# A change to a kernel

A Trainium2 kernel in raw Bass. Each change is traced through the code before it is run; then its result is given, and at the end why.

## The inputs

From the reference program:

~~~python
D_MODEL = 1024
BATCH = 1
SEQ = 512
DEPTH = 1
DEC_BATCH = 8
DEC_SEQ = 8
PAST_LEN = 1024
PAGE_SIZE = 128
N_META = 16
HA = 4
DQK = 64
DVA = 128
HB = 4
DKB = 128
DVB = 128
CONV_W = 4
CHUNK = 64
QA_W = HA * 2 * DQK
KA_W = HA * 2 * DQK
VA_W = HA * DVA
CONV_DIM = HB * DKB * 2 + HB * DVB
Z_W = HB * DVB
PROJ_W = QA_W + KA_W + VA_W + CONV_DIM + Z_W + 2 * HB
MIX_W = HA * DVA + HB * DVB
HP = 8
NK = 128
N_EXPERTS = NK * NK
DPK = 256
PEER_TOPK = 16
PEER_BLOCK = 128
Q_BLOCK = 128
EPS = 1e-6
kernel_name = 'hymba_diffattn_gdn_peer_step'
_drawn_inputs = setup_inputs
def setup_inputs(seed: int = 0) -> dict:
    key = jax.random.key(seed)
    ks = jax.random.split(key, 32)
    f32 = jnp.float32
    def nrm(k, shape, s):
        return jax.random.normal(k, shape, f32) * s
    n_pages = PAST_LEN // PAGE_SIZE
    n_used = DEC_BATCH * n_pages
    n_pool = n_used + (n_used + 3) // 4
    page_table = jax.random.permutation(ks[6], n_pool)[:n_used].reshape(DEC_BATCH, n_pages).astype(jnp.int32)
    a_log = jnp.log(jax.random.uniform(ks[16], (DEPTH, HB), f32, 1.0, 16.0))
    dt = jnp.exp(jax.random.uniform(ks[17], (DEPTH, HB), f32, math.log(1e-3), math.log(1e-1)))
    dt_bias = dt + jnp.log(-jnp.expm1(-dt))
    return {
        'x_prompt': nrm(ks[0], (BATCH, SEQ, D_MODEL), 1.0),
        'x_sample': nrm(ks[1], (DEC_BATCH, DEC_SEQ, D_MODEL), 1.0),
        'cache_k': nrm(ks[2], (DEPTH, n_pool, PAGE_SIZE, HA, 2 * DQK), 1.0),
        'cache_v': nrm(ks[3], (DEPTH, n_pool, PAGE_SIZE, HA, DVA), 1.0),
        'state_ssm': nrm(ks[4], (DEPTH, DEC_BATCH, HB, DVB, DKB), 0.1),
        'state_conv': nrm(ks[5], (DEPTH, DEC_BATCH, CONV_W - 1, CONV_DIM), 1.0),
        'page_table': page_table,
        'meta_tokens': nrm(ks[7], (N_META, D_MODEL), 1.0),
        'norm1': 1.0 + nrm(ks[8], (DEPTH, D_MODEL), 0.05),
        'w_in': nrm(ks[9], (DEPTH, D_MODEL, PROJ_W), D_MODEL ** -0.5),
        'conv_w': nrm(ks[10], (DEPTH, CONV_W, CONV_DIM), CONV_W ** -0.5),
        'q_norm': 1.0 + nrm(ks[11], (DEPTH, DQK), 0.05),
        'k_norm': 1.0 + nrm(ks[12], (DEPTH, DQK), 0.05),
        'lam_q1': nrm(ks[13], (DEPTH, DQK), 0.1),
        'lam_k1': nrm(ks[14], (DEPTH, DQK), 0.1),
        'lam_q2': nrm(ks[15], (DEPTH, DQK), 0.1),
        'lam_k2': nrm(ks[18], (DEPTH, DQK), 0.1),
        'attn_subln': 1.0 + nrm(ks[19], (DEPTH, DVA), 0.05),
        'a_log': a_log,
        'dt_bias': dt_bias,
        'gdn_norm': 1.0 + nrm(ks[20], (DEPTH, DVB), 0.05),
        'w_out': nrm(ks[21], (DEPTH, MIX_W, D_MODEL), MIX_W ** -0.5),
        'norm2': 1.0 + nrm(ks[22], (DEPTH, D_MODEL), 0.05),
        'peer_wq': nrm(ks[23], (DEPTH, D_MODEL, HP * DPK), D_MODEL ** -0.5),
        'peer_keys': nrm(ks[24], (DEPTH, HP, 2, NK, DPK // 2), (DPK // 2) ** -0.5),
        'peer_u': nrm(ks[25], (DEPTH, N_EXPERTS, D_MODEL), D_MODEL ** -0.5),
        'peer_v': nrm(ks[26], (DEPTH, N_EXPERTS, D_MODEL), 0.3),
    }
def setup_inputs(seed=0):
    import zlib
    import numpy as np
    out = dict(_drawn_inputs(seed))
    spreads = {}
    factors = {'lam_q2': 4.916}
    for name, (base, spread) in spreads.items():
        noise = np.random.default_rng([zlib.crc32(name.encode()), seed]).standard_normal(out[name].shape)
        drawn = base * np.exp(spread * noise) if base else spread * noise
        out[name] = __import__('jax').numpy.asarray(drawn.astype(out[name].dtype))
    for name, factor in factors.items():
        out[name] = (out[name] * factor).astype(out[name].dtype)
    return out
~~~

## The kernel

This version passes the check below. Parts that the changes do not touch are left out, as marked.

~~~python
from contextlib import ExitStack
import numpy as np
import concourse.bass as bass
from concourse import mybir
from concourse.alu_op_type import AluOpType as ALU
F32 = mybir.dt.float32
I32 = mybir.dt.int32
U32 = mybir.dt.uint32
U16 = mybir.dt.uint16
ACT = mybir.ActivationFunctionType
AX = mybir.AxisListType
D = 1024
KC = D // 128
SEQ, META = 512, 16
NPOS = META + SEQ
DB, DS = 8, 8
NSAMP = DB * DS
PAST, PAGE = 1024, 128
NPG = PAST // PAGE
NH = 4
DQ = 64
HD = 128
HW = NH * HD
# ... lines 24 to 27 left out
NT = PT + 1
MROW = NSAMP
LAST = NSAMP + META
TOK = PT * 128 + LAST
# ... lines 32 to 35 left out
HP, NK, TOPK = 8, 128, 16
# ... lines 37 to 54 left out
LAST_OF = [max(n for n, unit in enumerate(UNITS) if unit[2] == v) for v in range(len(VISITS))]
# ... lines 56 to 58 left out
QK = [("k", PT), ("q", PT)] + [("k", t) for t in range(PT)] + [("q", t) for t in range(PT)]
# ... lines 60 to 73 stand in the diff
def tables():
# ... lines 75 to 117 left out
def columns(table):
    out, at = {}, 0
# ... lines 120 to 124 left out
STAY_AT, NSTAY = columns(STAY)
EARLY_AT, NEARLY = columns(EARLY)
# ... lines 127 to 143 left out
def early_at(k):
    return -5000.0 + k
def unit_len(n):
    return 6.9 if n < 4 else 10.4 if n < 15 else 12.1 if n < LATE else 9.0
def unit_at(n):
# ... lines 149 to 152 left out
    if n < LATE:
        return early_at(169.4 + 12.1 * (n - 15))
# ... lines 155 to 157 left out
def conv_at(m):
# ... lines 159 to 165 stand in the diff
        return route_at(0, 7.5)
    if u < 2:
        return early_at((49.55, 54.9)[u])
    n = QK_UNIT[u] + (2 if QK[u][0] == "k" else 1)
    return after(n, -0.05 if u == NT + 1 else -0.1)
# ... lines 171 to 177 stand in the diff
    return SLOTS * (n - 1) + (74 if n < PT else 66) + 1.05 * k
# ... lines 179 to 182 left out
def hybrid_step(nc: bass.Bass, i, o, stay_table, early_table, past_table):
    ctx = ExitStack()
    with ctx:
# ... lines 186 to 193 left out
        def sem(name):
            return nc.alloc_semaphore(name)
# ... lines 196 to 205 left out
        hres = keep("hres", [128, 2, D])
# ... lines 207 to 217 left out
        def st(name, rows=128, width=None):
            at, w = STAY_AT[name]
# ... lines 220 to 226 left out
        R = stage({"zone": ([128, 2, ZONE], F32), "rT": ([128, KC, 128], F32)})
        keep("room", [128, 2 * ZONE + KC * 128])
        F = stage({
            "early": ([128, NEARLY], F32), "xin": ([128, 2, D], F32), "gain1": ([128, KC], F32), "sS": ([128, NH, DB, HD], F32), "oT": ([128, 2, NH, NSAMP], F32),
            "cs": ([128, 3, HW], F32), "bss": ([128, 8], F32), "bms": ([128, 8], F32), "brs": ([128, 8], F32),
            "ss": ([128, NT], F32), "ms": ([128, NT], F32),
            "small": ([128, 4 * DQ + 2 * NH], F32), "ba": ([128, NT, 2 * NH], F32), "ta": ([128, NT, NH], F32), "tb": ([128, NT, NH], F32), "tc": ([128, NT, NH], F32),
            "gw": ([NSAMP, DB, NH], F32), "bias_past": ([128, PAST], F32), "pages": ([1, DB * NPG], I32),
# ... lines 235 to 263 left out
        bias_new = F["oT"][:, :, :, :].rearrange("p a h r -> p (a h r)")[:, 0:NPAIR * NSAMP]
        Qd = qt[:, :, :].rearrange("p h r -> p (h r)")[:, 0:NH * 96].rearrange("p (h c) -> p h c", h=NH)
        osamp = R["zone"][:, :, 8 * HW:9 * HW]
        baT = R["rT"][0:2 * NH, :, :].rearrange("p k r -> p (k r)")[:, 0:TOK]
# ... lines 268 to 278 stand in the diff
        def ea(name, rows=128, width=None):
            at, w = EARLY_AT[name]
            return F["early"][0:rows, at:at + (width or w)]
        bank = [ctx.enter_context(nc.psum_tensor(f"bank{b}", [128, 512], F32)) for b in range(8)]
# ... lines 283 to 290 left out
        s_vecs = sem("history_and_vectors_loaded")
        s_set = sem("buffers_set")
        s_ss = sem("token_squares_summed")
# ... lines 294 to 312 left out
        s_vst = sem("v_stored")
# ... lines 314 to 320 stand in the diff
        s_bss = sem("gdn_squares_summed")
# ... lines 322 to 326 left out
        s_bac = sem("small_columns_copied")
        s_bad = sem("small_columns_added")
# ... lines 329 to 419 left out
        def keys_half(part):
            return R["zone"][:, part % 2, KC * HW:ZONE].rearrange("p (s n) -> p s n", s=4)
        def load_of(p, values, half, seq):
            return 8 * p + 4 * values + 2 * half + seq
        def cache_quarter(k):
# ... lines 425 to 432 stand in the diff
        s_e = sem("scores_exp")
# ... lines 434 to 446 left out
        s_ds = sem("sample_scores")
        s_dadd = sem("sample_scores_biased")
# ... lines 449 to 451 left out
        s_dwc = sem("sample_weights_copied")
        s_dpv = sem("sample_values_weighted")
# ... lines 454 to 498 left out
        with nc.Block() as block:
            @block.sync
            def _(sp):
# ... lines 502 to 508 stand in the diff
                            sp.dma_start(xin[n][0:NSAMP], i["x_sample"].rearrange("b s d -> (b s) d")).then_inc(s_x[n], 16)
                            sp.dma_start(xin[n][MROW:LAST], i["meta_tokens"]).then_inc(s_x[n], 16)
                def tables_loads():
                    yield early_at(0.1)
# ... lines 513 to 523 stand in the diff
                        sp.wait_ge(s_dpv, NPAIR)
# ... lines 525 to 535 left out
                def conv_inputs():
                    for m in range(3 * NT):
# ... lines 538 to 541 left out
                        if n == 0:
                            if m:
                                sp.wait_ge(s_conv, 3 * (m - 1) + 1)
                            sp.dma_start(cw, i["conv_w"][0:1, :, ch].broadcast_to([128, CONV_W, HW])).then_inc(s_cw, 16)
                        yield conv_at(m) - 8
# ... lines 547 to 553 stand in the diff
                        else:
                            sp.wait_ge(s_vecs, 112)
                        b = conv_buffer[m]
                        if t == PT:
                            for j in range(CONV_W):
                                sp.dma_start(cv[b][0:NSAMP, j, :], samp_rows[:, j:j + DS, ch]).then_inc(s_cv[b], 16)
                            sp.dma_start(cv[b][MROW:LAST, :, :], taps(0, META, ch)).then_inc(s_cv[b], 16)
                        else:
                            sp.dma_start(cv[b][:, :, :], taps(META + 128 * t, 128, ch)).then_inc(s_cv[b], 16)
                def spills(m):
# ... lines 564 to 569 left out
                    sp.dma_start(kqv_sp[ORDER[n]][:, HW * HOME[sec]:HW * HOME[sec] + HW], F["cs"][:, m % 3, :]).then_inc(s_spill[m % 3], 16)
# ... lines 571 to 579 left out
                def k_store(u):
                    yield after(QK_UNIT[u], 4)
                    sp.wait_ge(s_qkn, 2 * (u + 1))
                    for r, rows, prompt, first in out_rows(QK[u][1]):
                        dst = (o["k_prompt"][0, 0] if prompt else o["k_sample"][0].rearrange("b s h d -> (b s) h d")).rearrange("r h d -> r (h d)")
                        sp.dma_start(dst[first:first + rows, :], F["qkn"][r:r + rows, u % 2, :]).then_inc(s_kst[u % 2], 16)
# ... lines 586 to 622 left out
                def route_loads(n):
                    for part in range(6):
# ... lines 625 to 637 left out
                        else:
                            sp.dma_start(R["zone"][:, part % 2, :], i["w_route"][part - 2]).then_inc(s_wr[part % 2], 16)
                def residual_load(n):
                    yield route_at(n, -1)
                    if n < PT:
                        sp.wait_ge(s_wt, NH * (n + 1))
                        sp.dma_start(G["S"][:, 0, 0:D], i["x_prompt"][0, 128 * n:128 * n + 128, :]).then_inc(s_x2, 16)
                    else:
                        sp.wait_ge(s_wt, NH * PT)
                        sp.wait_ge(s_h2, 2 * PT)
# ... lines 648 to 659 stand in the diff
                        for seq in range(2):
                            k = load_of(p, 0, half, seq)
                            pages = []
# ... lines 663 to 672 stand in the diff
                    yield SLOTS * t + slots(t) + 2.6
                    sp.wait_ge(s_yo, 2 * (t + 1))
                    if t < PT:
                        sp.dma_start(o["y_prompt"][0, 128 * t:128 * t + 128, :], hres[:, t % 2, :]).then_inc(s_yst, 16)
                    else:
                        sp.dma_start(o["y_sample"].rearrange("b s d -> (b s) d"), hres[0:NSAMP, t % 2, :]).then_inc(s_yst, 16)
# ... lines 679 to 691 left out
            def _(pool):
# ... lines 693 to 699 left out
                for sec in range(3):
                    pool.dma_start(pre[0:PRE_PROMPT, sec * HW:(sec + 1) * HW], zrow).then_inc(s_vecs, 16)
                pool.dma_start(samp_rows[:, 0:CONV_W - 1, :], i["state_conv"][0]).then_inc(s_vecs, 16)
                pool.dma_start(F["pages"][:, :], i["page_table"].rearrange("b g -> (b g)").rearrange("(a n) -> a n", a=1)).then_inc(s_vecs, 16)
                pool.dma_start(F["gains"][:, :], i["gains"][0:1, :].broadcast_to([128, 2 * DQ + HD])).then_inc(s_gain, 16)
# ... lines 705 to 711 stand in the diff
                    nc.gpsimd.tensor_tensor(F["rstd"][0:rows, t:t + 1], F["ms"][0:rows, t:t + 1], minus_half[0:rows, 0:1], ALU.pow).then_inc(s_rstd, 1)
# ... lines 713 to 733 left out
                def gdn_rstd(u):
                    yield gdn_out_at(u, 2.5)
                    rows = OUT_ROWS[ORDER[u]]
                    pool.wait_ge(s_oms, u + 1)
# ... lines 738 to 744 stand in the diff
                            k = load_of(p, 1, half, seq)
                            pages = []
# ... lines 747 to 755 stand in the diff
                def sample_out_rstd():
                    yield past_at(NPAIR, 3)
                    pool.wait_ge(s_ams, 1)
                    nc.gpsimd.tensor_tensor(F["prs"][:, :], F["pms"][:, :], minus_half[:, 0:NH], ALU.pow).then_inc(s_ars, 1)
                def clear_state():
                    yield past_at(NPAIR - 1, 20)
                    pool.wait_ge(s_dw, NPAIR)
# ... lines 763 to 780 left out
                for m, (t, n) in enumerate(ALL):
# ... lines 782 to 789 left out
                    elif m >= RING:
                        pool.wait_ge(s_vd, m - RING + 1 - added_before(m - RING))
                    nc.gpsimd.indirect_dma_start(uv[:, m % RING, :], None, i["peer_uv"], bass.IndirectOffsetOnAxis(ap=eidx[:, t % 2, n:n + 1], axis=0)).then_inc(s_uv[m % RING], 16)
            @block.scalar
# ... lines 794 to 800 stand in the diff
                        if n == 4:
# ... lines 802 to 816 stand in the diff
                    b, k = entry_bank("unit", n)
# ... lines 818 to 823 left out
                    if g < 4:
# ... lines 825 to 829 left out
                        if g < 3:
                            nc.scalar.activation(F["raw"][0:rows, c % 2, :], ps[0:rows, :], ACT.Copy, scale=rstd).then_inc(s_bank[b], 1)
                            act.wait_ge(s_bank[b], k + 1)
                            for row, rr, dram in pre_rows(t):
                                c0 = g * HW
                                act.dma_start(dram[..., c0:c0 + HW], F["raw"][row:row + rr, c % 2, :]).then_inc(s_raw[c % 2], 16)
                        else:
                            nc.scalar.activation(F["raw"][0:rows, c % 2, :], ps[0:rows, :], ACT.Silu, scale=rstd).then_inc(s_bank[b], 1)
                    elif g == 4:
                        if t < PT:
                            act.wait_ge(s_dpv, NPAIR)
# ... lines 841 to 845 left out
                        if t == PT:
                            act.dma_start(vmeta[:, :], vtok[MROW:LAST, t, :]).then_inc(s_vmeta, 16)
                    else:
                        u = QK_UNIT.index(n)
                        if u < 2:
                            act.wait_ge(s_ss, 1)
# ... lines 852 to 855 left out
                        nc.scalar.activation(F["qkn"][0:rows, u % 2, :], ps[0:rows, :], ACT.Copy, scale=rstd).then_inc(s_bank[b], 1)
# ... lines 857 to 862 left out
                        nc.scalar.activation(F["raw"][0:rows, u % 2, :], F["qkn"][0:rows, u % 2, :], ACT.Square).then_inc(s_sq8, 1)
                def turn_copy(u):
# ... lines 865 to 870 left out
                    if kind == "k":
                        if t < PT:
                            act.wait_ge(s_ds, 2 * NPAIR)
                            act.wait_ge(s_dpv, NPAIR)
# ... lines 875 to 877 left out
                    elif t == 0:
                        act.wait_ge(s_ds, 2 * NPAIR)
                        parts = [(qt[:, :, :], 0, 128)]
                    else:
                        if t + 1 == PT:
                            act.wait_ge(s_qst, 32)
                        parts = [(F["qst"][:, (t + 1) % 2, :].rearrange("p (h r) -> p h r", h=NH), 0, 128)]
                    for dst, r, n in parts:
# ... lines 886 to 899 stand in the diff
                    for t in range(NT):
# ... lines 901 to 914 stand in the diff
                    nc.scalar.activation(eG[:, 0:64], bank[5][:, 0:64], ACT.Exp)
                    nc.scalar.activation(eG[0:LAST, 64:72], bank[5][0:LAST, 64:72], ACT.Exp)
                    nc.scalar.activation(eG[:, 72:112], bank[5][:, 72:112], ACT.Exp).then_inc(s_gatea, 1)
                def conv_silu(m):
                    sec, n = divmod(m, NT)
                    rows = ROWS[ORDER[n]]
# ... lines 921 to 926 stand in the diff
                    if m < 2 * NT:
# ... lines 928 to 935 stand in the diff
                        for h in range(NH):
                            cols, k = slice(h * HD, (h + 1) * HD), NH * (m % 2) + h
                            ins = nc.scalar.activation(F["qst"][0:rows, m % 2, cols], dst[:, cols], ACT.Square, accum_out=F["bss"][0:rows, k:k + 1])
                        ins.then_inc(s_bss, 1)
                def gdn(u):
# ... lines 941 to 947 left out
                    else:
                        act.wait_ge(s_ss, NT)
# ... lines 950 to 1009 left out
                def attention_head(n, h):
# ... lines 1011 to 1014 left out
                    for a in range(2):
                        S = G["S"][:, u % 2, a * NPOS:a * NPOS + META + nk]
                        nc.scalar.activation(S, S, ACT.Exp, bias=G["nm"][:, u % 2, a:a + 1], accum_out=G["Z"][:, u % 2, a:a + 1]).then_inc(s_e, 1)
# ... lines 1018 to 1023 left out
                def attention_squares(n):
# ... lines 1025 to 1028 left out
                    for h in range(NH):
                        cols = slice(h * HD, (h + 1) * HD)
                        nc.scalar.activation(xn2[0:rows, n % 2, cols], bank[6][0:rows, cols], ACT.Square, accum_out=G["ass"][0:rows, h:h + 1]).then_inc(s_ass, 1)
                def spread_queries(p):
                    yield past_at(p - 1, 5) if p else early_at(57.5)
                    if p:
                        act.wait_ge(s_ds, 2 * p)
# ... lines 1036 to 1043 left out
                def past_weights(p):
# ... lines 1045 to 1058 stand in the diff
                    nc.scalar.activation(osamp[:, p % 2, :], bank[7][:, :], ACT.Copy).then_inc(s_doc, 1)
                def sample_out_squares():
                    yield past_at(NPAIR, 1)
                    act.wait_ge(s_dot, NPAIR // 2)
                    act.wait_ge(s_set, 5)
                    for h in range(NH):
                        cols = slice(h * HD, (h + 1) * HD)
                        nc.scalar.activation(osamp[NSAMP:128, 0, cols], bank[6][NSAMP:128, cols], ACT.Square, accum_out=F["pss"][NSAMP:128, h:h + 1]).then_inc(s_ass, 1)
# ... lines 1067 to 1078 left out
                def residual_square(n):
# ... lines 1080 to 1082 left out
                    nc.scalar.activation(xn2[:, n % 2, :], hres[:, n % 2, :], ACT.Square, accum_out=G["ss2"][:, n:n + 1]).then_inc(s_ss, 1)
# ... lines 1084 to 1094 left out
                def query_copy(n, g):
# ... lines 1096 to 1107 left out
                    r0, rows, at = (0, 128, g) if n < PT else (64 * (g // 2), 64, g % 2)
# ... lines 1109 to 1129 left out
                for m, (t, n) in enumerate(ALL):
                    advance(work, m + WEIGH)
                    cols, eye = (128, st("ident")) if t < PT else (NSAMP, st("ident_twice"))
                    at = slice(m % 8, m % 8 + 1)
                    act.wait_ge(s_h, m + 1)
                    nc.scalar.activation(G["gel"][:, at], G["h"][:, at], ACT.Gelu).then_inc(s_dg, 1)
# ... lines 1136 to 1138 left out
                    nc.scalar.activation(G["ew"][:, at], G["gel"][:, at], ACT.Copy, scale=gate[:, t % 2, n:n + 1]).then_inc(s_dg, 1)
# ... lines 1140 to 1145 left out
                    nc.scalar.activation(G["diag"][:, d % DIAGS, 0:cols], eye, ACT.Copy, scale=G["ew"][:, at]).then_inc(s_dg, 1)
            @block.vector
            def _(dve):
                count = Count(dve)
                def per_head(x, rows):
# ... lines 1151 to 1157 stand in the diff
                            dve.wait_ge(s_xTl[n], 16)
                        else:
# ... lines 1160 to 1166 stand in the diff
                    nc.vector.tensor_scalar(F["ms"][0:rows, t:t + 1], F["ss"][0:rows, t:t + 1], 1.0 / D, EPS, ALU.mult, ALU.add).then_inc(s_ms, 1)
                def gates():
                    yield early_at(26)
                    dve.wait_ge(s_gain, 16)
                    count.done(nc.vector.tensor_scalar(F["gain_q"][:, :], F["gain_q"][:, :], DQ ** -0.5, None, ALU.mult), s_gate)
                    yield early_at(50)
                    dve.wait_ge(s_vecs, 112)
# ... lines 1174 to 1184 stand in the diff
                    count.done(nc.vector.tensor_scalar(lam[:, 0:1], lam[:, 0:1], -LAM_INIT, None, ALU.add), s_gate)
# ... lines 1186 to 1199 stand in the diff
                    count.done(nc.vector.tensor_tensor(g_all[:, :, :], ta[:, :, :], F["nega"][:, :].unsqueeze(1).broadcast_to([128, NT, NH]), ALU.mult), s_gate)
                    count.done(nc.vector.tensor_scalar(tc[:, :, :], beta_all[:, :, :], 1.0, None, ALU.add), s_gate)
                    count.done(nc.vector.reciprocal(beta_all[:, :, :], tc[:, :, :]), s_gate)
                    count.inc(nc.vector.tensor_tensor(F["gw"][:, :, :], g_all[0:NSAMP, PT, :].unsqueeze(1).broadcast_to([NSAMP, DB, NH]),
                                                      ea("seq_rows", NSAMP).unsqueeze(2).broadcast_to([NSAMP, DB, NH]), ALU.mult), s_gate)
                    yield early_at(90)
                    dve.wait_ge(s_gatea, 6)
                    count.inc(nc.vector.tensor_tensor(bG[:, 0:PT, :], beta_all[:, 0:PT, :], eG[:, 0:16].rearrange("p (t h) -> p t h", h=NH), ALU.mult), s_gate)
                    count.inc(nc.vector.tensor_tensor(bG[0:LAST, PT, :], beta_all[0:LAST, PT, :], eG[0:LAST, 64:68], ALU.mult), s_gate)
                def conv(m):
                    sec, n = divmod(m, NT)
                    rows = ROWS[ORDER[n]]
                    x = cv[conv_buffer[m]][0:rows]
                    yield conv_at(m)
                    dve.wait_ge(s_cv[conv_buffer[m]], 16 * conv_loads(m))
# ... lines 1215 to 1219 left out
                    if m < 2 * NT:
# ... lines 1221 to 1225 left out
                        nc.vector.tensor_scalar(F["bms"][0:rows, r], F["bss"][0:rows, r], EPS, None, ALU.add).then_inc(s_bms, 1)
# ... lines 1227 to 1233 left out
                def qk_norm(u):
# ... lines 1235 to 1245 left out
                    qkn = F["qkn"][0:rows, r, :].rearrange("p (a d) -> p a d", d=DQ)
# ... lines 1247 to 1391 left out
                def past_bias(p):
# ... lines 1393 to 1397 left out
                    for half in range(2):
                        cols = slice(512 * half, 512 * half + 512)
# ... lines 1400 to 1420 left out
                def residual(n):
# ... lines 1422 to 1426 left out
                    for half in range(2):
                        dve.wait_ge(s_yp, 2 * n + half + 1)
                        cols = slice(512 * half, 512 * half + 512)
# ... lines 1430 to 1438 left out
                def choose(n, heads):
# ... lines 1440 to 1505 left out
                    at = slice(TOPK * heads[0], TOPK * (heads[-1] + 1))
# ... lines 1507 to 1522 left out
                def output(t):
# ... lines 1524 to 1527 left out
                    for half in range(2):
                        cols = slice(512 * half, 512 * half + 512)
# ... lines 1530 to 1540 left out
                for m, (t, n) in enumerate(ALL):
# ... lines 1542 to 1545 left out
                    nc.vector.tensor_tensor_reduce(out=uv[:, m % RING, 0:D], in0=uv[:, m % RING, 0:D], in1=xn2[:, t % 2, :], scale=1.0, scalar=0.0,
                                                   op0=ALU.mult, op1=ALU.add, accum_out=G["h"][:, m % 8:m % 8 + 1]).then_inc(s_h, 1)
                advance(work, NEVER - 1)
            @block.tensor
            def _(pe):
                def unit(n):
# ... lines 1552 to 1554 left out
                    for part in range(4):
# ... lines 1556 to 1563 left out
                        for kk in (2 * part, 2 * part + 1):
# ... lines 1565 to 1571 stand in the diff
                    for kk in range(0, KC, 2):
                        for r in range(2):
                            nc.tensor.matmul(bank[2][32 * r:32 * r + 2 * NH, :], lhsT=F["wba"][:, kk + r, :], rhs=F["xnT"][:, 0:KC * SEQ].rearrange("p (t k r) -> p t k r", t=PT, k=KC)[:, :, kk + r, :], start=kk == 0, stop=kk == KC - 2)
# ... lines 1575 to 1581 stand in the diff
                        ins = nc.tensor.transpose(bank[6][0:rows, 2 * NH * t:2 * NH * t + 2 * NH], baT[:, 128 * t:128 * t + rows], st("ident", 2 * NH, 2 * NH))
                    ins.then_inc(s_bap, 1)
                def turn(u):
# ... lines 1585 to 1589 left out
                    for h in range(NH):
# ... lines 1591 to 1600 stand in the diff
                    nc.tensor.matmul(bank[5][:, 16:32], lhsT=ea("after_prompt"), rhs=g, start=True, stop=True)
                    for n in range(2):
                        nc.tensor.matmul(bank[5][:, 32 + 16 * n:48 + 16 * n], lhsT=ea("chunk_rows")[:, 128 * n:128 * n + 128], rhs=g, start=True, stop=True)
                    nc.tensor.matmul(bank[5][0:LAST, 64:68], lhsT=ea("upto_last", LAST, LAST), rhs=last, start=True, stop=True)
# ... lines 1605 to 1608 left out
                def gdn(u):
# ... lines 1610 to 1649 left out
                    for h in range(NH):
                        at = (h % 2) * 256
# ... lines 1652 to 1759 left out
                def attention_head(n, h):
# ... lines 1761 to 1769 left out
                    if h == 0 and n == 0:
                        for kind, k in (("unit", V0), ("turn", 0), ("turn", 2), ("turn", NT + 1)):
                            b, at = entry_bank(kind, k)
                            pe.wait_ge(s_bank[b], at + 1)
# ... lines 1774 to 1799 left out
                def past(p):
                    for half in range(2):
                        yield past_at(p, (0, 4)[half])
                        pe.wait_ge(s_keys[half], 16 + 128 * (p + 1))
                        if half == 0:
# ... lines 1805 to 1811 stand in the diff
                                ins = nc.tensor.matmul(bank[2 + half][32 * h:32 * h + 32, :].rearrange("p (g k) -> p g k", g=4), lhsT=Qd[:, h, 32 * seq:32 * seq + 32],
                                                       rhs=cache_quarter(load_of(p, 0, half, seq))[:, :, h * PAGE:(h + 1) * PAGE], start=seq == 0, stop=seq == 1)
                        if half:
                            for seq in range(2):
# ... lines 1816 to 1832 stand in the diff
                    pe.wait_ge(s_vals, 256 * (p + 1))
                    for g in range(4):
                        for half in range(2):
                            for seq in range(2):
                                at = 64 * (4 * half + g) + 32 * seq
                                r0 = 64 * half + 32 * seq
                                nc.tensor.matmul(bank[7][r0:r0 + 32, :], lhsT=past_wT[:, at:at + 32], rhs=cache_quarter(load_of(p, 1, half, seq))[:, g, :], start=g == 0, stop=half == 0 and g == 3)
                    for seq in range(2):
                        r0 = 64 + 32 * seq
# ... lines 1842 to 1848 stand in the diff
                            for odd in range(2):
                                at = 128 * odd + 32 * h
                                ins = nc.tensor.matmul(bank[6][r0:r0 + 32, h * HD:(h + 1) * HD], lhsT=ea("pick")[:, at:at + 32], rhs=osamp[:, odd, h * HD:(h + 1) * HD], start=odd == 0, stop=odd == 1)
# ... lines 1852 to 1872 left out
                                ins = nc.tensor.matmul(bank[6 + half][:, :], lhsT=R["rT"][:, k, :], rhs=weights_half(half)[:, k, :], start=k == 0, stop=k == KC - 1)
# ... lines 1874 to 1887 left out
                            ins = nc.tensor.transpose(bank[4 + half][:, k * 128:(k + 1) * 128], R["rT"][:, 4 * half + k, :], st("ident"))
# ... lines 1889 to 1901 left out
                            ins = nc.tensor.matmul(bank[6 + g % 2][:, 128 * s:128 * s + 128], lhsT=weights_half(g)[:, k, 128 * s:128 * s + 128], rhs=R["rT"][:, k, :],
                                                   start=k == 0, stop=k == KC - 1)
# ... lines 1904 to 1977 left out
~~~

## The check

Each version is built for the chip and then run in the instruction-level simulator with its race detector on. The run must end, and the outputs must be finite and agree with the reference within bounds. A version can fail by a data race, a semaphore race, a deadlock, NaN or inf, wrong values, a read of memory that it has not written, or a refusal by the build. The simulator fills memory that was never written with NaN and refuses most reads of bytes that still belong to an earlier tile.

## Change 1, to the kernel above

~~~diff
--- before.py
+++ after.py
@@ -60,14 +60,14 @@
 QK_UNIT = [[n for n, (g, t, _) in enumerate(UNITS) if (g, t) == (5 if kind == "k" else 6, tile)][0] for kind, tile in QK]
 LATE = len(UNITS) - 2
 PIECES = 6
-PAGE_BUFFERS = 6
+PAGE_BUFFERS = 8
 NPAIR = DB // 2
-QUARTERS = 8 * NPAIR
 RING = 8
 DIAGS = 4
 WEIGH, SUM, USED = 0.4, 1.3, 1.5
 NORMED = (9.2, 9.4)
 TURNED = 15.5
+SUMMED = (20.5, 60, 66, 72, 77)
 ZONE = KC * HW + 4 * NK
 FRONT = 11680
 NEVER = 1.0e9
@@ -159,7 +159,7 @@
     return after(C0 + m, 13)
 def gdn_at(u, k):
     if u < 2:
-        return early_at((182, 284)[u] + (2.06, 2.15)[u] * k)
+        return early_at((184, 286)[u] + (2.06, 2.15)[u] * k)
     return SLOTS * (u - 2) + 11.5 + 0.85 * k
 def turn_at(u):
     if u == 2 * NT - 1:
@@ -171,7 +171,7 @@
 def gdn_out_at(u, k):
     return gdn_at(u, (37 if u == 0 else 36) + k)
 def past_at(p, k):
-    return early_at(64 + 26 * p + k)
+    return early_at(66 + 26 * p + k)
 def att_at(n, k):
     return SLOTS * (n - 1) + (50 + 1.1 * k if n < PT else 64 + 0.7 * (k - 16))
 def route_at(n, k):
@@ -268,11 +268,10 @@
         F["lam4"] = F["small"][:, 0:4 * DQ].rearrange("p (n d) -> p n d", n=4)
         F["dtb"], F["nega"] = (F["small"][:, 4 * DQ + NH * n:4 * DQ + NH * (n + 1)] for n in range(2))
         F["gain_q"], F["gain_k"], F["gn"] = F["gains"][:, 0:DQ], F["gains"][:, DQ:2 * DQ], F["gains"][:, 2 * DQ:]
-        squares = [F[name][:, :, :].rearrange("p a n -> p (a n)") for name in ("qkn", "qst")]
         zrow = F["qst"][0:PRE_PROMPT, 0, :]
-        xin = [F["xin"][:, 0, :], F["xin"][:, 1, :], hres[:, 0, :], hres[:, 1, :], R["zone"][:, 0, 0:D]]
-        cv = [x.rearrange("p a (j n) -> p (a j) n", j=2) for x in (F["xin"][:, :, :], hres[:, :, :], R["zone"][:, 0, 0:2 * D].rearrange("p (a n) -> p a n", a=2), R["zone"][:, 1, 0:2 * D].rearrange("p (a n) -> p a n", a=2))]
-        conv_buffer = [m % 4 if m <= 2 * NT else (m + 1) % 2 for m in range(3 * NT)]
+        xin = [F["xin"][:, 0, :], hres[:, 0, :], hres[:, 1, :], R["rT"][:, :, :].rearrange("p k r -> p (k r)"), F["cs"][:, 0:2, :].rearrange("p a n -> p (a n)")]
+        cv = [x.rearrange("p a (j n) -> p (a j) n", j=2) for x in (F["xin"][:, :, :], hres[:, :, :])]
+        conv_buffer = [m % 2 for m in range(3 * NT)]
         cw = F["taps"][:, :, :]
         sST = hres[:, 0, :].rearrange("p (b v) -> p b v", b=DB)
         kdw = hres[0:NSAMP, 1, :].rearrange("p (b k) -> p b k", b=DB)
@@ -314,7 +313,7 @@
         s_vmeta = sem("v_meta_moved")
         s_gate = sem("gate_steps_dve")
         s_gatea = sem("gate_steps_act")
-        s_cv = [sem(f"conv_rows_loaded{r}") for r in range(4)]
+        s_cv = [sem(f"conv_rows_loaded{r}") for r in range(2)]
         s_cw = sem("conv_weights_loaded")
         s_conv = sem("conv_steps")
         s_cs = sem("conv_silu")
@@ -425,8 +424,9 @@
             b = k % PAGE_BUFFERS
             if b < 2:
                 return F["sS"][:, 2 * b:2 * b + 2, :, :].rearrange("p h b k -> p (h b k)").rearrange("p (g n) -> p g n", g=4)
-            if b < 4:
-                return R["zone"][:, b - 2, 4 * HW:8 * HW].rearrange("p (g n) -> p g n", g=4)
+            if b in (2, 3, 6, 7):
+                at = 4 * HW * (b < 4)
+                return R["zone"][:, b % 2, at:at + 4 * HW].rearrange("p (g n) -> p g n", g=4)
             return vtok[:, 0:PT, :] if b == 4 else kT[:, :, META:NPOS]
         s_sc = sem("scores")
         s_sadd = sem("scores_biased")
@@ -502,7 +502,7 @@
                 quarter_k = KC // 4 * HW
                 def x_loads():
                     for n, t in enumerate(ORDER):
-                        yield early_at(1.0 if n == 0 else 26 + 6 * n)
+                        yield early_at((1.0, 42, 48, 53, 58)[n])
                         if t < PT:
                             sp.dma_start(xin[n], i["x_prompt"][0, 128 * t:128 * t + 128, :]).then_inc(s_x[n], 16)
                         else:
@@ -513,11 +513,11 @@
                     sp.dma_start(F["gain1"][:, :], i["norm1_turned"]).then_inc(s_ident, 16)
                     yield early_at(0.12)
                     sp.dma_start(st("ident"), stay_table[:, 0:128]).then_inc(s_ident, 16)
-                    yield early_at(33)
+                    yield early_at(54)
                     sp.dma_start(F["wba"][:, :, :], i["w_ba"]).then_inc(s_tables, 16)
-                    yield early_at(34.5)
+                    yield early_at(56)
                     sp.dma_start(stay[:, 128:], stay_table[:, 128:]).then_inc(s_tables, 16)
-                    yield early_at(35.5)
+                    yield early_at(59)
                     sp.dma_start(F["early"][:, :], early_table).then_inc(s_tables, 16)
                     for h in range(NH):
                         yield past_at(NPAIR, 1 + 3 * h)
@@ -547,7 +547,7 @@
                         if conv_before(m):
                             sp.wait_ge(s_cs, conv_before(m))
                         else:
-                            sp.wait_ge(s_ss, (2, 4, NT, NT)[m])
+                            sp.wait_ge(s_ss, (1, 3)[m])
                         sp.wait_ge(s_raw[m % 2], 16 * raw_count(m))
                         if n:
                             sp.wait_ge(s_raw[(m - 1) % 2], 16 * raw_count(m - 1))
@@ -648,12 +648,12 @@
                         for r in range(2):
                             sp.dma_start(G["S"][NSAMP * r:NSAMP * r + NSAMP, 0, 0:D], i["x_sample"].rearrange("b s d -> (b s) d")).then_inc(s_x2, 16)
                 def past_biases():
-                    yield early_at(38)
+                    yield early_at(46)
                     sp.dma_start(bias_past[:, :], past_table[:, 0:PAST]).then_inc(s_pg, 16)
                     sp.dma_start(bias_new, past_table[:, PAST:]).then_inc(s_pg, 16)
                 def key_loads(p):
                     for half in range(2):
-                        yield (past_at(p - 1, (4.2, 21.5)[half]) if p else early_at(40 + half))
+                        yield past_at(p - 1, 5 + 2 * half) if p else early_at(38.5 + half)
                         if p == 0:
                             sp.wait_ge(s_vecs, 112)
                             sp.wait_ge(s_xnT, 2)
@@ -663,10 +663,8 @@
                             for g in range(4):
                                 n = (2 * p + seq) * NPG + 4 * half + g
                                 pages.append(sp.value_load(F["pages"][0:1, n:n + 1], min_val=0, max_val=i["cache_kT"].shape[0] - 1))
-                            if p and half == 0:
-                                sp.wait_ge(s_ds, 2 * p)
-                            elif p:
-                                sp.wait_ge(s_dpv, p)
+                            if p:
+                                sp.wait_ge(s_ds, 2 * (p - 1) + half + 1)
                             for g in range(4):
                                 sp.dma_start(cache_quarter(k)[:, g, :], i["cache_kT"][bass.ds(pages[g], 1)].rearrange("g p n -> (g p) n")).then_inc(s_keys[half], 16)
                 def store(t):
@@ -705,7 +703,7 @@
                 pool.dma_start(F["small"][:, :], i["small"][0:1, :].broadcast_to([128, 4 * DQ + 2 * NH])).then_inc(s_vecs, 16)
                 pool.dma_start(ga[:, :], i["attn_subln"][0:1, :].broadcast_to([128, HD])).then_inc(s_vecs, 16)
                 def x_rstd(n):
-                    yield early_at(21.2 if n == 0 else 38.2 + 5 * n)
+                    yield early_at(SUMMED[n] + 0.6)
                     t = ORDER[n]
                     rows = ROWS[t]
                     pool.wait_ge(s_ms, n + 1)
@@ -738,7 +736,7 @@
                     nc.gpsimd.tensor_tensor(ors[0:rows, :], oms[0:rows, :], minus_half[0:rows, 0:NH], ALU.pow).then_inc(s_ors, 1)
                 def value_loads(p):
                     for half in range(2):
-                        yield past_at(p, 2.3) if half else past_at(p - 1, 21.6) if p else early_at(42)
+                        yield past_at(p - 1, 27 + half) if p else early_at(42 + 9 * half)
                         if p == 0 and half == 0:
                             pool.wait_ge(s_vecs, 112)
                         for seq in range(2):
@@ -747,9 +745,7 @@
                             for g in range(4):
                                 n = (2 * p + seq) * NPG + 4 * half + g
                                 pages.append(pool.value_load(F["pages"][0:1, n:n + 1], min_val=0, max_val=i["cache_v"].shape[0] - 1))
-                            if half:
-                                pool.wait_ge(s_ds, 2 * p + 1)
-                            elif p:
+                            if p:
                                 pool.wait_ge(s_dpv, p)
                             for g in range(4):
                                 pool.dma_start(cache_quarter(k)[:, g, :], i["cache_v"][bass.ds(pages[g], 1)].rearrange("g p n -> (g p) n")).then_inc(s_vals, 16)
@@ -794,7 +790,7 @@
             def _(act):
                 def xT_loads():
                     for n, t in enumerate(ORDER):
-                        yield early_at((0, 0.1, 29, 30, 31)[n])
+                        yield early_at((0, 28.9, 42, 46, 50)[n])
                         first, many = KC * 128 * t, KC * ROWS[t]
                         if n == 1:
                             act.wait_ge(s_w[5], 16)
@@ -802,15 +798,13 @@
                             act.wait_ge(s_ident, 32)
                         act.dma_start(F["xnT"][:, first:first + many], i["x_turned"][:, first:first + many]).then_inc(s_xTl[n] if n < 4 else s_ident, 16)
                 def x_squares(n):
-                    yield early_at(20.5 if n == 0 else 37.5 + 5 * n)
+                    yield early_at(SUMMED[n])
                     t = ORDER[n]
                     rows = ROWS[t]
                     act.wait_ge(s_x[n], 32 if t == PT else 16)
                     if n:
                         act.wait_ge(s_ss, n)
-                    if n == 1:
-                        act.wait_ge(s_vecs, 112)
-                    nc.scalar.activation(squares[n > 0][0:rows, :], xin[n][0:rows], ACT.Square, accum_out=F["ss"][0:rows, t:t + 1]).then_inc(s_ss, 1)
+                    nc.scalar.activation(xin[n][0:rows], xin[n][0:rows], ACT.Square, accum_out=F["ss"][0:rows, t:t + 1]).then_inc(s_ss, 1)
                 def unit_copy(n):
                     g, t, _ = UNITS[n]
                     rows = ROWS[t]
@@ -886,14 +880,15 @@
                         ins = nc.scalar.activation(dst, src[:, :, r:r + n], ACT.Copy)
                     ins.then_inc(s_bank[b], 1)
                 def gates():
-                    yield early_at(52)
+                    yield early_at(60.5)
                     act.wait_ge(s_gate, 3)
                     nc.scalar.activation(lam[:, 2:4], lam[:, 0:2], ACT.Exp).then_inc(s_gatea, 1)
-                    yield early_at(56)
+                    yield past_at(0, 15)
                     act.wait_ge(s_bap, 1)
+                    act.wait_ge(s_ss, NT)
                     nc.scalar.activation(baT[:, 0:SEQ], bank[2][32:32 + 2 * NH, :], ACT.Copy).then_inc(s_bac, 1)
                     nc.scalar.activation(baT[:, SEQ:TOK], bank[3][32:32 + 2 * NH, 0:LAST], ACT.Copy).then_inc(s_bac, 1)
-                    yield early_at(68)
+                    yield past_at(0, 24.5)
                     act.wait_ge(s_bap, 2)
                     act.wait_ge(s_set, 2)
                     act.wait_ge(s_rstd, NT)
@@ -901,14 +896,14 @@
                         rows = ROWS[t]
                         ins = nc.scalar.activation(F["ba"][0:rows, t, :], bank[6][0:rows, 2 * NH * t:2 * NH * (t + 1)], ACT.Copy, scale=F["rstd"][0:rows, t:t + 1])
                     ins.then_inc(s_bac, 1)
-                    yield early_at(73)
+                    yield past_at(1, 2)
                     act.wait_ge(s_gate, 12)
                     nc.scalar.activation(beta_all[:, :, :], F["ba"][:, :, 0:NH], ACT.Exp, scale=-1.0).then_inc(s_gatea, 1)
                     nc.scalar.activation(F["nega"][:, :], F["nega"][:, :], ACT.Exp).then_inc(s_gatea, 1)
                     nc.scalar.activation(F["tb"][:, :, :], F["tb"][:, :, :], ACT.Exp, scale=-1.0).then_inc(s_gatea, 1)
                     act.wait_ge(s_gatea, 4)
                     nc.scalar.activation(F["tb"][:, :, :], F["tb"][:, :, :], ACT.Ln, bias=1.0).then_inc(s_gatea, 1)
-                    yield early_at(87)
+                    yield past_at(1, 23)
                     act.wait_ge(s_bap, 3)
                     nc.scalar.activation(nG[:, 0:16], bank[5][:, 0:16], ACT.Copy, scale=-1.0)
                     nc.scalar.activation(nG[0:LAST, 64:68], bank[5][0:LAST, 64:68], ACT.Copy, scale=-1.0)
@@ -921,6 +916,8 @@
                     dst = F["cs"][0:rows, m % 3, :] if n else kqv[0:rows, HOME[sec], :, :].rearrange("p h d -> p (h d)")
                     yield conv_at(m) + 4.5
                     act.wait_ge(s_conv, 3 * (m + 1))
+                    if m == 1:
+                        act.wait_ge(s_ss, NT)
                     if n and spill_count(m) > 1:
                         act.wait_ge(s_spill[m % 3], 16 * (spill_count(m) - 1))
                     nc.scalar.activation(dst, cv[conv_buffer[m]][0:rows, 0, :], ACT.Silu).then_inc(s_cs, 1)
@@ -928,8 +925,6 @@
                         yield conv_at(m) + 5.2
                         act.wait_ge(s_cs, m + 1)
                         act.wait_ge(s_vecs, 112)
-                        if m == 0:
-                            act.wait_ge(s_ss, NT)
                         if m >= 2:
                             act.wait_ge(s_bss, m - 1)
                             act.wait_ge(s_bms, m - 1)
@@ -1045,14 +1040,14 @@
                     yield past_at(p, 9)
                     act.wait_ge(s_dadd, 4 * (p + 1))
                     nc.scalar.activation(past_S, past_S, ACT.Exp, bias=past_dm, accum_out=past_dZ).then_inc(s_de, 1)
-                    yield past_at(p, 17)
+                    yield past_at(p, 18.5)
                     act.wait_ge(s_dw, p + 1)
                     if p:
                         act.wait_ge(s_dpv, p)
                     nc.scalar.activation(past_wT, bank[5][:, :], ACT.Copy).then_inc(s_dwc, 1)
                     nc.scalar.activation(past_wTn[0:NSAMP, :], bank[6][0:NSAMP, 0:64], ACT.Copy).then_inc(s_dwc, 1)
                 def past_out(p):
-                    yield past_at(p, 24)
+                    yield past_at(p, 25)
                     act.wait_ge(s_dpv, p + 1)
                     if p >= 2:
                         act.wait_ge(s_dot, 1)
@@ -1151,7 +1146,7 @@
                     return x.unsqueeze(2).broadcast_to([rows, NH, HD])
                 def xT_gains():
                     for n, t in enumerate(ORDER):
-                        yield early_at((1, 30, 41.2, 41.4, 41.6)[n])
+                        yield early_at((1, 38, 55, 62, 70)[n])
                         if n == 0:
                             dve.wait_ge(s_ident, 32)
                         if n < 4:
@@ -1160,7 +1155,7 @@
                             dve.wait_ge(s_ident, 48)
                         nc.vector.tensor_tensor(xT(t), xT(t), F["gain1"][:, :].unsqueeze(2).broadcast_to([128, KC, ROWS[t]]), ALU.mult).then_inc(s_xnT, 1)
                 def x_mean(n):
-                    yield early_at(21 if n == 0 else 38 + 5 * n)
+                    yield early_at(SUMMED[n] + 0.4)
                     t = ORDER[n]
                     rows = ROWS[t]
                     dve.wait_ge(s_ss, n + 1)
@@ -1174,11 +1169,7 @@
                     for n in range(2):
                         count.inc(nc.vector.tensor_tensor_reduce(out=F["lam4"][:, 2 * n, :], in0=F["lam4"][:, 2 * n, :], in1=F["lam4"][:, 2 * n + 1, :], scale=1.0, scalar=0.0,
                                                                  op0=ALU.mult, op1=ALU.add, accum_out=lam[:, n:n + 1]), s_gate)
-                    yield early_at(56.5)
-                    for n, (cols, b, many) in enumerate(((slice(0, SEQ), 2, SEQ), (slice(SEQ, TOK), 3, LAST))):
-                        dve.wait_ge(s_bac, n + 1)
-                        nc.vector.tensor_tensor(baT[:, cols], baT[:, cols], bank[b][0:2 * NH, 0:many], ALU.add).then_inc(s_bad, 1)
-                    yield early_at(61)
+                    yield past_at(0, 8.6)
                     dve.wait_ge(s_tables, 48)
                     dve.wait_ge(s_gatea, 1)
                     count.done(nc.vector.tensor_tensor(lam[:, 0:1], lam[:, 3:4], lam[:, 2:3], ALU.subtract), s_gate)
@@ -1186,14 +1177,18 @@
                     count.done(nc.vector.tensor_scalar(ga[:, :], ga[:, :], 1.0 - LAM_INIT, None, ALU.mult), s_gate)
                     count.done(nc.vector.tensor_scalar(sgn[:, 0:1], ea("second"), lam[:, 0:1], None, ALU.mult), s_gate)
                     count.done(nc.vector.tensor_tensor(sgn[:, 0:1], sgn[:, 0:1], ea("first"), ALU.add), s_gate)
-                    yield early_at(72)
+                    yield past_at(0, 15.5)
+                    for n, (cols, b, many) in enumerate(((slice(0, SEQ), 2, SEQ), (slice(SEQ, TOK), 3, LAST))):
+                        dve.wait_ge(s_bac, n + 1)
+                        nc.vector.tensor_tensor(baT[:, cols], baT[:, cols], bank[b][0:2 * NH, 0:many], ALU.add).then_inc(s_bad, 1)
+                    yield past_at(0, 25)
                     dve.wait_ge(s_bac, 3)
                     ba, ta, tb, tc = F["ba"], F["ta"], F["tb"], F["tc"]
                     count.done(nc.vector.tensor_tensor(ta[:, :, :], ba[:, :, NH:2 * NH], F["dtb"][:, :].unsqueeze(1).broadcast_to([128, NT, NH]), ALU.add), s_gate)
                     count.done(nc.vector.tensor_scalar(tb[:, :, :], ta[:, :, :], -1.0, None, ALU.mult), s_gate)
                     count.done(nc.vector.tensor_tensor(tb[:, :, :], tb[:, :, :], ta[:, :, :], ALU.max), s_gate)
                     count.done(nc.vector.tensor_scalar(ta[:, :, :], ta[:, :, :], 0.0, None, ALU.max), s_gate)
-                    yield early_at(77)
+                    yield past_at(1, 5.5)
                     dve.wait_ge(s_gatea, 5)
                     count.done(nc.vector.tensor_tensor(ta[:, :, :], ta[:, :, :], tb[:, :, :], ALU.add), s_gate)
                     count.done(nc.vector.tensor_scalar(F["nega"][:, :], F["nega"][:, :], -1.0, None, ALU.mult), s_gate)
@@ -1565,7 +1560,8 @@
                             ins = nc.tensor.matmul(bank[b][0:rows, :], lhsT=xT(t)[:, kk, :], rhs=F["w"][:, piece % PIECES, kk % 2, :], start=kk == 0, stop=kk == KC - 1)
                         ins.then_inc(s_proj, 1)
                 def small_columns():
-                    yield early_at(49.7)
+                    yield past_at(0, 12.5)
+                    pe.wait_ge(s_dadd, 3)
                     pe.wait_ge(s_tables, 48)
                     pe.wait_ge(s_ident, 32)
                     pe.wait_ge(s_xnT, NT)
@@ -1575,7 +1571,8 @@
                         for r in range(2):
                             ins = nc.tensor.matmul(bank[3][32 * r:32 * r + 2 * NH, 0:LAST], lhsT=F["wba"][:, kk + r, :], rhs=xT(PT)[:, kk + r, :], start=kk == 0, stop=kk == KC - 2)
                     ins.then_inc(s_bap, 1)
-                    yield early_at(66)
+                    yield past_at(0, 21.5)
+                    pe.wait_ge(s_dwc, 2)
                     pe.wait_ge(s_bad, 2)
                     for t in range(NT):
                         rows = ROWS[t]
@@ -1591,10 +1588,10 @@
                         ins = nc.tensor.transpose(bank[b][:, h * rows:(h + 1) * rows], F["qkn"][0:rows, u % 2, h * HD:(h + 1) * HD], st("ident", rows, rows))
                     ins.then_inc(s_qkT_ps, 1)
                 def decay_totals():
-                    yield past_at(0, 21.5)
+                    yield past_at(1, 21.5)
                     pe.wait_ge(s_gate, 18)
                     pe.wait_ge(s_tables, 48)
-                    pe.wait_ge(s_dwc, 2)
+                    pe.wait_ge(s_dwc, 4)
                     g = g_all[:, 0:PT, :].rearrange("p t h -> p (t h)")
                     last = g_all[0:LAST, PT, :]
                     nc.tensor.matmul(bank[5][:, 0:16], lhsT=st("upto_prompt"), rhs=g, start=True, stop=True)
@@ -1805,7 +1802,6 @@
                             pe.wait_ge(s_qd, 4 * (p + 1))
                             if p:
                                 pe.wait_ge(s_dadd, 4 * p)
-                            else:
                                 pe.wait_ge(s_bad, 2)
                         for seq in range(2):
                             for h in range(NH):
@@ -1816,17 +1812,17 @@
                                 for h in range(NH):
                                     ins = nc.tensor.matmul(bank[4][32 * h:32 * h + 32, 0:NSAMP], lhsT=Qd[:, h, 32 * seq:32 * seq + 32], rhs=kT[:, h, NPOS:TOK], start=seq == 0, stop=seq == 1)
                         ins.then_inc(s_ds, 1)
-                    yield past_at(p, 15)
+                    yield past_at(p, 16.5)
                     pe.wait_ge(s_dn, 3 * (p + 1))
                     if p:
                         pe.wait_ge(s_dwc, 2 * p)
+                        pe.wait_ge(s_bac, 3)
+                    if p >= 2:
                         pe.wait_ge(s_gatea, 6)
-                    else:
-                        pe.wait_ge(s_bac, 3)
                     for g in range(NPG):
                         nc.tensor.matmul(bank[5][:, 64 * g:64 * g + 64], lhsT=past_S[:, g * PAGE:(g + 1) * PAGE], rhs=past_fold, start=True, stop=True)
                     nc.tensor.matmul(bank[6][0:NSAMP, 0:64], lhsT=past_S[:, PAST:], rhs=past_fold, start=True, stop=True).then_inc(s_dw, 1)
-                    yield past_at(p, 19.5)
+                    yield past_at(p, 21)
                     pe.wait_ge(s_dwc, 2 * (p + 1))
                     if p:
                         pe.wait_ge(s_doc, p)
@@ -1842,7 +1838,7 @@
                         ins = nc.tensor.matmul(bank[7][r0:r0 + 32, :], lhsT=past_wTn[0:NSAMP, 32 * seq:32 * seq + 32], rhs=vtok[0:NSAMP, PT, :], start=False, stop=True)
                     ins.then_inc(s_dpv, 1)
                     if p % 2:
-                        yield past_at(p, 26.2)
+                        yield past_at(p, 27.2)
                         pe.wait_ge(s_doc, p + 1)
                         r0 = NSAMP + 32 * (p // 2)
                         for h in range(NH):
~~~

### Trace

1. The hunks, in diff order.
- Constants: `PAGE_BUFFERS` 6 to 8, `QUARTERS` removed, `SUMMED` added.
- `gdn_at` and `past_at` move 2 later, so `past_at(p, k)` = early 66 + 26p + k.
- `squares` goes. `xin` takes the first half of `F["xin"]`, both halves of `hres`, `rT` and `F["cs"]`. `cv` shrinks to two buffers, and so does `s_cv`.
- `cache_quarter`: buffers 6 and 7 take zone columns 0:4*HW.
- SP: later x, table and bias loads; conv load waits `(1, 3)[m]`; key loads wait on `s_ds`.
- Pool: `x_rstd` times; value loads wait on `s_dpv`.
- ACT: xT times, in-place squares, gate times, `s_ss` waits in `gates` and `conv_silu`, later past copies.
- DVE: xT and mean times, gate steps moved to `past_at`, the `s_bad` adds moved after the lambda steps.
- PE: `small_columns` inside past(0) with waits on `s_dadd` and `s_dwc`, `decay_totals` inside past(1), past's waits shifted by a pair.

2. Page buffers. `load_of` is 8p + 4*values + 2*half + seq, so modulo 8 keys take 0..3 and values 4..7 for every p. Buffers 2 and 3 give `at` = 2048 (columns 2048:4096), and 6 and 7 give 0:2048. `osamp` is 8*HW:9*HW = 4096:4608. ZONE is 4608, so all are disjoint and in bounds.

3. Are buffers overwritten while being read? Key half h of pair p waits `s_ds >= 2*(p-1)+h+1`. For p=1 that is 1 and 2, the increments of the score matmuls that read those halves; for p=3 it is 5 and 6. Values of pair p wait `s_dpv >= p`, the increment after the value matmuls of p-1. PE had waited `256*p` on `s_vals` and `16 + 128*p` on `s_keys[half]` before those reads, so shared DMA counts are full before new loads start. This closes. The first loads into zone columns 0:2048 no longer meet an `xin` or `cv` view there.

4. The x tiles. `xin[3]` is rT, 1024 columns; `baT` uses the same bytes on 8 partitions. Its first writer on ACT now waits `s_ss >= NT`, so all squares are complete. `xin[4]` is `cs` slots 0 and 1. The silu of m=0 has n=0 and writes `kqv`; m=1 is the first to write `cs` and waits `s_ss >= NT`. Conv load 0 into `F["xin"]` waits `s_ss >= 1`; conv load 1 into `hres` waits 3, covering x tiles 1 and 2. In-place Square reads and writes one SBUF tile of equal shape, which is legal.

5. Could the m=1 silu be queued on ACT ahead of the last square? The square is at early 77. The conv starts 13 after its unit, but `C0` and `after` are left out, so its order rests on unseen lines. The later units and the conv load waits on `s_ss` fit a conv 1 after 77.

6. PSUM banks 2 and 3. `small_columns` at past_at(0, 12.5) = 78.5 follows both score halves of p=0 (66 and 70) on PE and waits `s_dadd >= 3`. The add lines are left out; three of four per pair is consistent with three score banks read. For p=1, scores wait `s_dadd >= 4` and `s_bad >= 2`, which follows `s_bac` 2.

7. Banks 5 and 6. Transposes at 87.5 wait `s_dwc >= 2`, so the p=0 copy of bank 6 is done. The p=1 weights at 108.5 wait `s_dwc >= 2` and `s_bac >= 3`. Decay totals at 113.5 wait `s_dwc >= 4`; p=2 weights wait `s_gatea >= 6`. The ownership is ordered.

8. Gate counts on DVE. gain_q is 1, two lambda sums make 3, five lambda and sign steps (one of them on a line not printed) make 8, four softplus steps make 12, which matches ACT's `s_gate, 12`. Then ta, nega, g_all, tc, reciprocal and gw make 18, which matches PE's wait. ACT's `s_gatea` goes 1, then 2..5, then 6 at the decay exponentials.

9. Times inside DVE `gates`. The sequence of yields after the change is 26, 50, past_at(0, 8.6) = 74.6, 81.5, 91, past_at(1, 5.5) = 97.5, and then the line outside every hunk, `yield early_at(90)`, followed by `dve.wait_ge(s_gatea, 6)`. The generator reaches the 90 only after its 97.5 section, so the 90 is already past and the wait lands on the DVE queue at about 97.5. Is `s_gatea` 6 obtainable by then?

10. Follow it. `s_gatea` 6 comes from ACT at past_at(1, 23) = 115, after `act.wait_ge(s_bap, 3)`. `s_bap` 3 comes from PE's `decay_totals`, now at past_at(1, 21.5) = 113.5, which waits `s_dwc >= 4`. `s_dwc` 3 and 4 are ACT's copies for p=1, which wait `s_dw >= 2`. That is PE's p=1 weight matmul, which waits `s_dn >= 6`. These normalising steps follow the p=1 exponential, placed on ACT at past_at(1, 9) = 101 behind `s_dadd >= 8`.

11. Who supplies `s_dadd` 8 and `s_dn` 6? The biasing is DVE's `past_bias(p)`. Scores of p=1 half 1 are issued on PE only at past_at(1, 4) = 96, the exponential is at 101 and the weights at 108.5, so the last biasing and the normalisation belong between about 98 and 108 on the DVE queue. The `s_dn` lines are left out, but normalisation must follow the exponential's sum, and per-partition work of this kind stands on DVE here. The Trainium skill's PSUM page says the VectorE queue is strict FIFO, so nothing behind the `s_gatea` wait passes it.

12. Cycle: DVE at `s_gatea` 6 -> ACT decay exponentials -> PE `decay_totals` at `s_dwc` 4 -> ACT p=1 copies -> PE p=1 weights -> `s_dn` 6 -> DVE behind its own wait. Before the change, `decay_totals` sat at 64 + 21.5 = 85.5 and waited `s_dwc` 2, ACT at 87, and DVE at 90 came after them with only p=0 behind it. Both producers moved to pair 1; the 90 did not. Only an `advance` that delays a yield behind its own time would avoid it, and nothing printed suggests one.

13. Weighing. Buffers, counts and PSUM sharing close on printed waits. The stale `early_at(90)` puts the DVE wait ahead of DVE's own pair-1 work, which that wait needs. It occurs on every schedule, so a hang is forecast; the residual doubt is the unprinted home of `s_dn` and the last biasing.

Verdict before the run: it deadlocks (chance of passing: 13 in 100).

### Result

The version deadlocked.

~~~text
DeadlockException: Deadlock detected!
simulate(): machine quiescent with 11 timeline(s) still parked — deadlock:
  Core 0: DVE waits for ACT, ACT waits for DVE.
  Core 0: DVE is stuck at I-9723 (TensorTensor, kernel.py:1202): gate_steps_act (Sem141) is 5 and must be >= 6. ACT I-4901 (Activation, kernel.py:912) would add 1, but comes 29 instructions after I-4864, where ACT is stuck.
  Core 0: ACT is stuck at I-4864 (Activation, kernel.py:1042): sample_scores_biased (Sem215) is 7 and must be >= 8. DVE I-9730 (TensorReduce, kernel.py:1400) would add 1, but comes 5 instructions after I-9723, where DVE is stuck; 8 more instructions would add to it.
  Core 0: PE is stuck at I-13621 (EventSemaphore, just before kernel.py:1823): sample_weight_steps (Sem217) is 3 and must be >= 6. DVE I-9736 (Reciprocal, kernel.py:1404) would add 1, but comes 9 instructions after I-9723, where DVE is stuck; 8 more instructions would add to it.
  Core 0: SP is stuck at I-820 (DMACopy, kernel.py:570): g
~~~

## Trying a fix

Steps 9 to 12 found it: DVE waits for `gate_steps_act` 6, has 5, at line 1202, while ACT needs `sample_scores_biased` 8, has 7. PE needs `sample_weight_steps` 6, has 3. The stale `early_at(90)` must follow ACT's `past_at(1, 23)`. The SP line is cut.

~~~diff
--- before.py
+++ after.py
@@ -1198,5 +1198,5 @@
                     count.inc(nc.vector.tensor_tensor(F["gw"][:, :, :], g_all[0:NSAMP, PT, :].unsqueeze(1).broadcast_to([NSAMP, DB, NH]),
                                                       ea("seq_rows", NSAMP).unsqueeze(2).broadcast_to([NSAMP, DB, NH]), ALU.mult), s_gate)
-                    yield early_at(90)
+                    yield past_at(1, 25)
                     dve.wait_ge(s_gatea, 6)
                     count.inc(nc.vector.tensor_tensor(bG[:, 0:PT, :], beta_all[:, 0:PT, :], eG[:, 0:16].rearrange("p (t h) -> p t h", h=NH), ALU.mult), s_gate)
~~~

The wait moves to early 117, behind DVE's pair-1 biasing and normalisation and after ACT's exponentials at 115, so the printed cycle opens. Its time is still before pair 2's scores at 118, and no count or buffer changes. The remaining risk is a fault that the hang hid: the shared x and convolution buffers, or an order set by lines left out. One late yield of this kind was found, so passing is more likely than not. Chance of passing: 72 in 100.

The patched version passed the check.

The run confirms that the later yield removes the deadlock in the simulator; the patched version was not run on a chip. It cures the fault and gives up only the earlier place of the two `bG` products, with the change kept whole. The cause's "must follow ACT's `past_at(1, 23)`" is too strict: following the DVE work that ACT's exponentials, and what stands ahead of them on ACT's queue, need, directly and through other engines, is enough. The forecast placed the pair-1 DVE work from left-out lines.

## Why change 1 failed

A wait must not stand, on an in-order queue, ahead of work that its own producer needs. The PSUM page calls the VectorE and ScalarE queues strict FIFO.

Before the change the old times protected these lines: `decay_totals` at 85.5 needed only pair 0's copies, ACT's exponentials came at 87 and DVE's wait at 90.

A chip would be harmed too: the debugging page lists unsatisfiable semaphore waits as a cause of hangs (not run on a chip).

The trace in hindsight. Steps 9 to 12 decided it. The ring that the message reports is shorter than step 12's: DVE and ACT close it alone, at `s_dadd` 8. Step 12's ring through PE holds as well: PE is stuck at `s_dn` 6, and `decay_totals`, which ACT's exponentials need, comes later on its queue. So a wait moved only behind the `s_dadd` 8 increment would still hang.

Step 8 is false where it says of the lambda and sign steps "one of them on a line not printed": all five are printed (subtract, `-LAM_INIT` add, `ga`, two on `sgn`), and 1 + 2 + 5 + 4 + 6 = 18 stands.

Step 11 inferred the place of the last biasing and of `s_dn` from left-out lines; the message confirms on DVE behind the stuck instruction the eighth `s_dadd` increment, a TensorReduce and not a bias add, and the `s_dn` steps. Step 12's doubt about `advance` is settled.

Steps 5 and 6 rested on left-out lines for conv timing and the `s_dadd` count; the patched version shows no failure there in the simulator.

To carry over. When generator steps are retimed by their yields, list every yield of the same generator, unmoved ones included, and check that each semaphore wait still comes after the work on its own queue that its producer needs.
